# A change to a kernel

A Trainium2 kernel in Tile. Each change is traced through the code before it is run; then its result is given, and at the end why.

## The inputs

From the reference program:

~~~python
D_MODEL = 1024
BATCH = 1
SEQ = 2048
DEPTH = 1
BRANCH_WIDTH = D_MODEL // 2
N_BRANCH = 3
LN_EPS = 1e-5
RW_HEAD_DIM = 64
RW_HEADS = BRANCH_WIDTH // RW_HEAD_DIM
RW_DECAY_RANK = 64
RW_ICLR_RANK = 64
RW_GN_EPS = 64e-5
M2_HEAD_DIM = 64
M2_HEADS = BRANCH_WIDTH // M2_HEAD_DIM
M2_GROUPS = 2
M2_STATE = 128
M2_CONV = 4
M2_CHUNK = 128
M2_EPS = 1e-5
GLA_HEADS = 4
GLA_KEY_DIM = BRANCH_WIDTH // 2
GLA_VAL_DIM = BRANCH_WIDTH
GLA_GATE_RANK = 16
GLA_GATE_TAU = 16.0
GLA_CHUNK = 64
GLA_EPS = 1e-5
DEEPNORM_ALPHA = (2.0 * DEPTH) ** 0.25
DEEPNORM_BETA = (8.0 * DEPTH) ** -0.25
RW_SHIFT_WIDTH = 3 * BRANCH_WIDTH + RW_DECAY_RANK + RW_ICLR_RANK
M2_XBC_WIDTH = BRANCH_WIDTH + 2 * M2_GROUPS * M2_STATE
IN_SIZES = (RW_SHIFT_WIDTH, BRANCH_WIDTH,
            M2_XBC_WIDTH, M2_HEADS, BRANCH_WIDTH,
            GLA_KEY_DIM, GLA_KEY_DIM, GLA_VAL_DIM, GLA_GATE_RANK, BRANCH_WIDTH,
            N_BRANCH * D_MODEL)
IN_WIDTH = sum(IN_SIZES)
~~~

The reference program's inputs, by name, type and shape:

~~~text
x: float32 [1, 2048, 1024]
c: float32 [1, 1024]
ada_w: float32 [1, 1024, 3072]
ada_b: float32 [1, 3072]
w_in: float32 [1, 1024, 8344]
rw_mu: float32 [1, 1664]
rw_w0: float32 [1, 512]
rw_w_up: float32 [1, 64, 512]
rw_a0: float32 [1, 512]
rw_a_up: float32 [1, 64, 512]
rw_k_k: float32 [1, 512]
rw_k_a: float32 [1, 512]
rw_r_k: float32 [1, 8, 64]
rw_ln_g: float32 [1, 512]
rw_ln_b: float32 [1, 512]
m2_conv_w: float32 [1, 4, 1024]
m2_conv_b: float32 [1, 1024]
m2_dt_bias: float32 [1, 8]
m2_a_log: float32 [1, 8]
m2_d_skip: float32 [1, 8]
m2_norm_w: float32 [1, 512]
gla_gk_up: float32 [1, 16, 256]
gla_gk_b: float32 [1, 256]
gla_norm_w: float32 [1, 128]
w_branch: float32 [1, 3, 512, 1024]
w_out: float32 [1, 1024, 1024]
post_g: float32 [1, 1024]
post_b: float32 [1, 1024]
~~~

## The kernel

This version passes the check below. Parts that the changes do not touch are left out, as marked.

~~~python
from contextlib import contextmanager
import numpy as np
import concourse.bass as bass
from concourse import mybir
F32 = mybir.dt.float32
F32R = mybir.dt.float32r
U32 = mybir.dt.uint32
AF = mybir.ActivationFunctionType
ALU = mybir.AluOpType
AX = mybir.AxisListType
PSUM = bass.MemoryType.PSUM
P = 128
SEQ = 2048
D = 1024
T = 512
NQ = SEQ // T
KD = D // P
ALPHA = 2.0 ** 0.25
CH = 64
NCH = T // CH
NU = 4
RW_C = float(np.exp(-0.5))
_V = {}
# ... lines 24 to 29 left out
NVEC = _n
_C = {}
_n = 0
for _name, _cnt in (("ident", P), ("gmask", P), ("causal", P), ("bones", P), ("one", 1),
                    ("eps5", 1), ("epsgn", 1), ("epskk", 1), ("expkk", 1), ("m24", 1),
                    ("scan64", T), ("scan128", T), ("ones", P)):
    _C[_name] = _n
    _n += _cnt
NCON = _n
def consts():
    a = np.zeros((P, NCON), np.float32)
    def put(name, v):
        v = np.asarray(v, np.float32)
        a[:, _C[name]:_C[name] + v.shape[1]] = v
# ... lines 44 to 47 left out
    put("causal", i[:, None] <= i[None, :])
    put("bones", i[:, None] // 64 == i[None, :] // 64)
    put("one", np.ones((P, 1)))
    put("ones", np.ones((P, P)))
    t = np.arange(T)
    put("scan64", np.broadcast_to(t % CH != 0, (P, T)))
# ... lines 54 to 63 left out
SBUF_TAGS = {
    "wr": (K2, 4), "wh": (K2, 4), "wl": (K2, 4), "hTh": (K2, KD), "hTl": (K2, KD),
    "ar": (K4, 4), "bk": (K4, 4), "A": (K4, 8), "Tt": (K4, 2), "iN": (K4, 1), "iU": (K4, 1), "ld": (K4, 1),
    "v": (K2, 4), "k": (K2, 2), "y": (K2, 2), "G": (520, 1),
    "r": (K2, 1), "d": (K2, 1), "GI": (K2, 1), "ta": (K2, 1), "sq": (K2, 1), "kn": (K2, 1), "th": (K2, 1),
    "wm": (K2, 1), "sgo": (K2, 1), "p2": (K2, 1), "iX": (256, 1), "ysq": (K2, 1),
    "cA": (K2, 1), "cB": (K2, 1), "wn": (K2, 1), "SV": (K2, 2), "bt": (256, 2), "st": (K2, 2), "hs": (128, 8),
    "up": (K2, 2), "gu": (256, 1), "rs": (K2, 1),
}
PSUM_TAGS = {"mm": 2, "pA": 1, "pB": 1, "pC": 1, "pD": 2, "pE": 1}
DECAY, SOON, LATE, NEXT, STATS, TILE = 100, -100, 300, 80, 40, 40
BEFORE, GAP = 8, 6
def sb(g, tag, shape, dt=F32):
    n, bufs = SBUF_TAGS[tag]
    size = 1
    for x in shape[1:]:
        size *= x
    assert size <= n, (tag, shape)
    t = g.sp.tile([P, n], dt, name=tag, tag=tag, bufs=bufs)[0:shape[0], 0:size]
    if len(shape) == 3:
        t = t.rearrange("p (a b) -> p a b", a=shape[1])
    elif len(shape) == 4:
        t = t.rearrange("p (a b c) -> p a b c", a=shape[1], b=shape[2])
    return t
def small(g, tag, shape, bufs=2):
    return g.sp.tile(list(shape), F32, name=tag, tag=tag, bufs=bufs)
def pt(g, tag, shape=(P, T)):
    t = g.pp.tile([P, T], F32, name=tag, tag=tag, bufs=PSUM_TAGS[tag])
    size = 1
    for x in shape[1:]:
        size *= x
    t = t[0:shape[0], 0:size]
    if len(shape) == 3:
        t = t.rearrange("p (a b) -> p a b", a=shape[1])
    elif len(shape) == 4:
        t = t.rearrange("p (a b c) -> p a b c", a=shape[1], b=shape[2])
    return t
@contextmanager
def later(g, n):
    with g.tc.high_priority(-n):
        yield
TILES = {}
_cols = []
def _tile(key, first):
    TILES[key] = len(_cols)
    _cols.append(first)
# ... lines 110 to 126 left out
NTILE = len(_cols)
GV = 4232
PAIR = [(3200, 8, 0), (4744, 16, 32)]
def build(tc, A, out, dbg=None, nq=NQ):
    nc = tc.nc
    g = Ctx()
    g.tc, g.nc, g.A, g.nq = tc, nc, A, nq
    dbg = dbg or {}
    dram = tc.dram_tile
    g.y_dram = [dbg[f"y{b}"] if f"y{b}" in dbg else dram([512, SEQ], F32, name=f"yd{b}") for b in range(3)]
    g.acs_dram = dram([NQ, 8, T], F32, name="acsd")
    g.gate_dram = dram([1, D], F32, name="gated")
    g.gates_dram = dram([NQ, 24, P, T], F32, name="gatesd")
    with tc.tile_pool(name="base", bufs=1) as base, tc.tile_pool(name="sp", bufs=1) as sp, \
            tc.tile_pool(name="pp", bufs=1, space=PSUM) as pp:
        g.base, g.sp, g.pp = base, sp, pp
        vec = base.tile([P, NVEC], F32, name="vec")
        nc.sync.dma_start(vec, A["vec"])
        cs = base.tile([P, _C["scan64"]], F32, name="cs")
        nc.sync.dma_start(cs, A["con"][:, :_C["scan64"]])
        g.scan = [base.tile([P, T], F32, name=f"scan{n}") for n in (64, 128)]
        g.vec = vec
        g.v = lambda name, i=0: vec[:, _V[name] + i:_V[name] + i + 1]
        g.c = lambda name, n=1: cs[:, _C[name]:_C[name] + n]
        g.ident = g.c("ident", P)
        g.cmask = base.tile([P, P], U32, name="cmask")
        nc.vector.tensor_scalar(g.cmask, g.c("causal", P), 0.5, None, ALU.is_gt)
        g.ones = base.tile([P, P], F32R, name="onesr")
        ones = sb(g, "th", [P, P])
        nc.sync.dma_start(ones, A["con"][:, _C["ones"]:_C["ones"] + P])
        nc.scalar.copy(g.ones, ones)
        g.csil = base.tile([P, KD], F32, name="csil")
        srcs = []
        g.planned, g.gated = [0] * NQ, [0] * NQ
        for q in range(nq):
            srcs += m_weights(g, q) + r_weights(g, q)
        srcs += o_weights(g, nq)
        g.W = Weights(g, srcs, 3)
        xn = norm_x(g, 0)
        ada_begin(g)
        m = m_begin(g)
        for q in range(nq):
            m.hT = [], []
            for k in range(KD):
                if q == 0 and k % 2 == 0:
                    ada(g, k // 2)
                split_h(g, m, h[k] if q else norm_h(g, xn, k))
                gla_values(g, m, k, ("pA", "pB", "pC", "pE") if q else ("pB", "pC", "pD", "pD"))
            mamba_gla(g, m, q)
            if q == 0:
                r = r_begin(g, nq)
            r.hT = m.hT
            fill = Fill(g, r, q, ("r", "end"))
            rwkv(g, r, q, fill)
            if q + 1 < nq:
                xn, h = norm_x(g, q + 1), []
                for k in range(KD):
                    with later(g, TILE // 2 * k):
                        h.append(norm_h(g, xn, k))
            fill.rest()
        phase_o(g, out, nq)
def ada_tile(g, k, n, tag):
    w = sb(g, tag, [P, D])
    g.nc.sync.dma_start(w, g.A["ada_w"].rearrange("(k p) n -> k p n", p=P)[k][:, n * D:(n + 1) * D])
    return w
def ada_sum(g, k, w, acc):
    c = g.csil[:, k:k + 1]
    if k == 0:
        g.nc.vector.tensor_scalar(acc, w, c, None, ALU.mult)
    else:
        g.nc.vector.scalar_tensor_tensor(acc, w, c, acc, ALU.mult, ALU.add)
def ada_begin(g):
    nc = g.nc
    cv = g.vec[:, _V["c"]:_V["c"] + KD]
    th = sb(g, "p2", [P, KD])
    nc.scalar.activation(th, cv, AF.Tanh, scale=0.5)
    nc.vector.scalar_tensor_tensor(g.csil, th, 1.0, cv, ALU.add, ALU.mult)
    nc.vector.tensor_scalar(g.csil, g.csil, 0.5, None, ALU.mult)
    g.shift, g.scale1 = [], []
def ada(g, b):
# ... lines 207 to 209 left out
    N = 256
    row, acc = pt(g, "mm", [1, N]), sb(g, "ar", [P, N])
    for h in range(2):
        w = []
        for i, tag in enumerate(("A", "bk")):
            t = sb(g, tag, [P, KD // 2, N])
            nc.sync.dma_start(t, src[h][:, :, i * D + b * N:i * D + (b + 1) * N])
# ... lines 217 to 221 left out
    line = sb(g, "bt", [1, N])
    nc.scalar.copy(line, row)
    col = pt(g, "mm", [P, 2, 2])
    for i in range(2):
        nc.tensor.matmul(col[:, 0, i:i + 1], line[:, i * P:(i + 1) * P], g.c("one")[0:1], start=True, stop=True)
        nc.tensor.matmul(col[:, 1, i:i + 1], acc[:, i * P:(i + 1) * P], g.c("one"), start=True, stop=True)
    shift, scale1 = (g.base.tile([P, 2], F32, name=f"{n}{b}") for n in ("shift", "scale"))
    nc.vector.tensor_tensor(shift, col[:, 0], ab[:, 2 * b:2 * b + 2], ALU.add)
# ... lines 230 to 232 left out
def ada_gate(g):
# ... lines 234 to 236 left out
        ada_sum(g, k, ada_tile(g, k, 2, "A"), acc)
    gb = sb(g, "ld", [1, D])
    nc.sync.dma_start(gb, g.A["adabg"][None, :])
    for n in range(2):
        ns = slice(n * 512, (n + 1) * 512)
        ps = pt(g, "pB", [1, 512])
        nc.tensor.matmul(ps, g.c("one"), acc[:, ns], start=True, stop=True)
        nc.vector.scalar_tensor_tensor(gb[:, ns], ps, 1.0, gb[:, ns], ALU.add, ALU.add)
    nc.sync.dma_start(g.gate_dram, gb)
class Weights:
    def __init__(self, g, srcs, ahead):
        self.g, self.ahead = g, ahead
        self.srcs = [s[:, i:i + 512] for s in srcs for i in range(0, s.shape[1], 512)]
        self.packed = [s is g.A["w_pair"] for s in srcs for i in range(0, s.shape[1], 512)]
        self.i = 0
        self.ready = []
    def _fetch(self):
# ... lines 254 to 256 left out
        if self.packed[self.i - 1]:
            raw = sb(g, "wr", [P, KD, 64])
            nc.sync.dma_start(raw, src.rearrange("p (k n) -> p k n", k=KD))
            hi, lo = sb(g, "wh", [P, 4, P], F32R), sb(g, "wl", [P, 4, P], F32R)
            for i, t in enumerate((hi, lo)):
                split2(g, raw[:, 4 * i:4 * i + 4], t[:, :, 0:64], t[:, :, 64:128])
        else:
            hi, lo = sb(g, "wh", [P, 512], F32R), sb(g, "wl", [P, 512], F32R)
            load_split(g, src, hi, lo, "wr")
        self.ready.append((hi, lo))
    def fetch(self):
        while self.i < len(self.srcs) and len(self.ready) <= self.ahead:
            self._fetch()
    def next(self):
        self.fetch()
        return self.ready.pop(0)
def wtile(g, key):
    if key == "dtgk":
        return g.A["w_pair"]
    return g.A["w_gv"][key[1]] if key[0] == "gv" else g.A["w_in"][TILES[key]]
def proj(g, ps, hT):
    nc = g.nc
    hh, hl = hT
    for k in range(KD):
        if k % 4 == 0:
            wh, wl = g.W.next()
        a, b = (w[:, k % 4 * P:(k % 4 + 1) * P] for w in (wh, wl))
        nc.tensor.matmul(ps, a, hh[k], start=k == 0, stop=False)
        nc.tensor.matmul(ps, a, hl[k], start=False, stop=False)
        nc.tensor.matmul(ps, b, hh[k], start=False, stop=k == KD - 1)
def proj_pair(g, ps, hT):
    hh, hl = hT
    w = g.W.next()
    for k in range(KD):
        a = w[k // 4][:, k % 4]
        g.nc.tensor.matmul(ps, a, hh[k], start=k == 0, stop=False)
        g.nc.tensor.matmul(ps, a, hl[k], start=False, stop=k == KD - 1)
def split2(g, src, hi, lo):
    g.nc.scalar.copy(hi, src)
    g.nc.vector.tensor_tensor(lo, src, hi, ALU.subtract)
def colsum(g, ps, x, tags, start, stop):
    hi, lo = (sb(g, tag, [P, T], F32R) for tag in tags)
    split2(g, x, hi, lo)
    with later(g, TILE):
        g.nc.tensor.matmul(ps, g.ones, hi, start=start, stop=False)
        g.nc.tensor.matmul(ps, g.ones, lo, start=False, stop=stop)
def load_split(g, src, hi, lo, stage):
    raw = sb(g, stage, [P, src.shape[1]])
    g.nc.sync.dma_start(raw, src)
    split2(g, raw, hi, lo)
def norm_x(g, q):
    nc = g.nc
    xn = [sb(g, "A", [P, D]) for _ in range(T // P)]
    mv, rs = small(g, "omv", [P, 4, 2]), small(g, "ors", [P, 4])
    st = small(g, "ost", [P, 4, 2, 6], 1)
    for tb, x in enumerate(xn):
        nc.sync.dma_start(x, g.A["x"][q * T + tb * P:q * T + (tb + 1) * P, :])
        for i in range(2):
            nc.vector.bn_stats(st[:, tb, i], x[:, i * 512:(i + 1) * 512])
        nc.vector.bn_aggr(mv[:, tb], st[:, tb])
    nc.scalar.activation(rs, mv[:, :, 1], AF.Ln, bias=g.c("eps5"))
    nc.scalar.activation(rs, rs, AF.Exp, scale=-0.5)
    for tb, x in enumerate(xn):
        nc.vector.tensor_scalar(x, x, mv[:, tb, 0:1], rs[:, tb:tb + 1], ALU.subtract, ALU.mult)
    return xn
def norm_h(g, xn, k):
    nc = g.nc
    p = pt(g, ("pA", "pE")[k % 2])
    for tb in range(T // P):
        nc.tensor.transpose(p[:, tb * P:(tb + 1) * P], xn[tb][:, k * P:(k + 1) * P], g.ident)
    h = sb(g, KEYS[k], [P, T])
    nc.scalar.activation(h, p, AF.Identity, scale=g.scale1[k // 2][:, k % 2:k % 2 + 1],
                         bias=g.shift[k // 2][:, k % 2:k % 2 + 1])
    return h
def split_h(g, m, h):
    a, b = sb(g, "hTh", [P, T], F32R), sb(g, "hTl", [P, T], F32R)
    split2(g, h, a, b)
    m.hT[0].append(a)
    m.hT[1].append(b)
def mproj(g, hT):
    ps = pt(g, "mm")
    proj(g, ps, hT)
    return ps
def m_weights(g, q):
    keys = [("gv", k) for k in range(KD)] + ["dtgk"]
    keys += [("xbc", n) for n in (0, 1, 4, 6)]
    keys += [("z", 0), ("z", 1)]
    keys += [("xbc", n) for n in (2, 3, 5, 7)] + [("z", 2), ("z", 3)]
    keys += gate_keys(g, q, ("m", "g"))
    for hp in range(2):
        keys += [("gg", 2 * hp), ("gg", 2 * hp + 1)]
        for n in "qk":
            keys += gate_keys(g, q, ("m", n + str(hp))) + [("g" + n, hp)]
        keys += gate_keys(g, q, ("m", "e" + str(hp)))
    return [wtile(g, key) for key in keys]
def m_begin(g):
    nc, base = g.nc, g.base
    m = Ctx()
    m.cw = base.tile([P, 40], F32, name="cwh")
    nc.vector.tensor_scalar(m.cw, g.vec[:, _V["cw"]:_V["cw"] + 40], 0.5, None, ALU.mult)
    m.nw = base.tile([P, 5], F32, name="nwh")
    nc.vector.tensor_scalar(m.nw[:, 0:4], g.vec[:, _V["m2nw"]:_V["m2nw"] + 4], 0.5, None, ALU.mult)
    nc.vector.tensor_scalar(m.nw[:, 4:5], g.v("glanw"), 0.5, None, ALU.mult)
    m.gkup = sb(g, "gu", [48, 256])
    nc.sync.dma_start(m.gkup[32:48], g.A["gk_up"])
    m.ahead = base.tile([8, 1], F32, name="ahead")
    nc.scalar.activation(m.ahead, g.v("alog")[0:8], AF.Exp)
    nc.vector.tensor_scalar(m.ahead, m.ahead, -1.0, None, ALU.mult)
    m.halo = base.tile([P, 8, 3], F32, name="halo")
    nc.vector.memset(m.halo, 0.0)
    nc.sync.dma_start(g.scan[1], g.A["con"][:, _C["scan128"]:_C["scan128"] + T])
    m.state = [None, None]
    m.stbuf = [sb(g, "st", [P, 2, 4, 64]) for _ in range(2)]
    m.gstate = [None, None]
    return m
def mamba_gla(g, m, q):
    nc = g.nc
    m.att = []
    for i in range(2):
        a = sb(g, "A", [P, 4, P])
        nc.gpsimd.memset(a, 0.0)
        m.att.append(a)
    ps = pt(g, "mm")
    proj_pair(g, ps, m.hT)
    m.gkd, dt, x = sb(g, "wm", [48, T]), sb(g, "d", [8, T]), sb(g, "ysq", [48, T])
    nc.scalar.copy(x, ps[64:112])
    nc.vector.tensor_tensor(m.gkd[32:48], ps[32:48], x[32:48], ALU.add)
    nc.vector.scalar_tensor_tensor(dt, ps[0:8], g.v("dtb")[0:8], x[0:8], ALU.add, ALU.add)
    with later(g, DECAY):
        m_decays(g, m, q, dt)
    xs0 = sb(g, "bk", [P, 2, T])
    bc0 = sb(g, "ar", [P, 2, T])
    for n, o in ((0, xs0[:, 0]), (1, xs0[:, 1]), (4, bc0[:, 0]), (6, bc0[:, 1])):
        conv(g, m, n, o)
    if q == 0:
        ada_gate(g)
    mamba_group(g, m, q, 0, xs0, bc0)
    xs1 = sb(g, "bk", [P, 2, T])
    bc1 = sb(g, "ar", [P, 2, T])
    for n, o in ((2, xs1[:, 0]), (3, xs1[:, 1]), (5, bc1[:, 0]), (7, bc1[:, 1])):
        conv(g, m, n, o)
    mamba_group(g, m, q, 1, xs1, bc1)
    gates_ahead(g, m, q, ("m", "g"))
    for hp in range(2):
        gla(g, m, q, hp)
def m_decays(g, m, q, dt):
    nc = g.nc
    e, u, ln = (sb(g, tag, [8, T]) for tag in ("GI", "ta", "kn"))
    nc.scalar.activation(e, dt, AF.Abs)
    nc.scalar.activation(e, e, AF.Exp, scale=-1.0)
    nc.vector.tensor_scalar(u, e, 1.0, None, ALU.add)
    nc.scalar.activation(ln, u, AF.Ln)
    nc.vector.scalar_tensor_tensor(u, u, -1.0, e, ALU.add, ALU.subtract)
    nc.scalar.activation(e, ln, AF.Exp, scale=-1.0)
    nc.vector.tensor_tensor(u, u, e, ALU.mult)
    nc.vector.tensor_tensor(ln, ln, u, ALU.subtract)
    nc.vector.scalar_tensor_tensor(dt, dt, 0.0, ln, ALU.max, ALU.add)
    nc.vector.tensor_scalar(u, dt, m.ahead, None, ALU.mult)
    acs = sb(g, "ysq", [8, T])
    nc.vector.tensor_tensor_scan(acs, g.scan[1][0:8], u, 0.0, ALU.mult, ALU.add)
    nc.sync.dma_start(g.acs_dram[q], acs)
    p = pt(g, "pD", [P, 4, 2, 8])
    for b in range(4):
        nc.tensor.transpose(p[:, b, 0], dt[:, b * P:(b + 1) * P], g.ident[0:8, 0:8])
        nc.tensor.transpose(p[:, b, 1], acs[:, b * P:(b + 1) * P], g.ident[0:8, 0:8])
    m.tok = small(g, "tok", [P, 4, 2, 8])
    nc.vector.tensor_copy(m.tok, p)
def conv(g, m, i, o):
    nc = g.nc
    ps = mproj(g, m.hT)
    R = sb(g, "G", [P, T + 3])
    with later(g, SOON):
        nc.scalar.copy(R[:, 3:], ps)
        nc.scalar.activation(o, ps, AF.Identity, scale=m.cw[:, 24 + i:25 + i], bias=m.cw[:, 32 + i:33 + i])
    nc.vector.tensor_copy(R[:, 0:3], m.halo[:, i])
    nc.vector.tensor_copy(m.halo[:, i], R[:, T:T + 3])
    for j in range(3):
        nc.vector.scalar_tensor_tensor(o, R[:, j:j + T], m.cw[:, j * 8 + i:j * 8 + i + 1], o,
                                       ALU.mult, ALU.add)
    th = sb(g, "th", [P, T])
    nc.scalar.activation(th, o, AF.Tanh)
    nc.vector.scalar_tensor_tensor(o, th, 1.0, o, ALU.add, ALU.mult)
def silu2(g, m, o):
    ps = mproj(g, m.hT)
    th = sb(g, "th", [P, T])
    with later(g, SOON):
        g.nc.scalar.activation(th, ps, AF.Tanh, scale=0.5)
        g.nc.vector.scalar_tensor_tensor(o, th, 1.0, ps, ALU.add, ALU.mult)
def mamba_group(g, m, q, gr, xs, bc):
    nc = g.nc
# ... lines 447 to 460 left out
    for b in range(4):
# ... lines 462 to 473 left out
        nc.tensor.transpose(p1[:, 2 * P:3 * P], Bc[:, bs], g.ident)
        nc.tensor.matmul(p1[:, 3 * P:4 * P], Bc[:, bs], Cc[:, bs], start=True, stop=True)
        sv = sb(g, "SV", [P, 2, 4, 64])
        xdt, xe = sv[:, 0], sv[:, 1]
        nc.vector.tensor_tensor(xdt, p1[:, 0:256].rearrange("p (h x) -> p h x", h=4),
                                tdt[:, b, :, None].to_broadcast([P, 4, 64]), ALU.mult)
        bcb = sb(g, "iX", [P, 2, P])
        Bt, cbm = bcb[:, 0], bcb[:, 1]
        nc.scalar.copy(Bt, p1[:, 256:384])
        nc.vector.tensor_tensor(cbm, p1[:, 384:512], g.c("causal", P), ALU.mult)
        nc.vector.tensor_tensor(xe, xdt, de[:, :, None].to_broadcast([P, 4, 64]), ALU.mult)
# ... lines 485 to 489 left out
        st = m.state[gr]
        p2 = pt(g, "pD", [P, 2, 2, P])
        for h in range(4):
            nc.tensor.matmul(p2[64 * (h % 2):64 * (h % 2) + 64, 0, h // 2], xdt[:, h], att[:, h],
                             start=True, stop=True)
        if st is not None:
            for i in range(2):
                nc.tensor.matmul(p2[:, 1, i], st[:, i * P:(i + 1) * P], Cc[:, bs], start=True, stop=True)
            yo = sb(g, "bt", [P, 2, P])
            nc.vector.tensor_tensor(yo, p2[:, 1], ea[:, :, bs], ALU.mult)
            nc.vector.tensor_tensor(y[:, :, bs], p2[:, 0], yo, ALU.add)
        else:
            nc.scalar.copy(y[:, :, bs], p2[:, 0])
        p3 = pt(g, "pD", [P, 256])
        nc.tensor.matmul(p3, Bt, xe.rearrange("p h x -> p (h x)"), start=True, stop=True)
        ns = m.stbuf[gr][:, b % 2]
        nf = ns.rearrange("p h x -> p (h x)")
        if st is not None:
            nc.vector.tensor_tensor(ns, st.rearrange("p (h x) -> p h x", h=4),
                                    cd[:, :, None].to_broadcast([P, 4, 64]), ALU.mult)
            nc.vector.tensor_tensor(nf, nf, p3, ALU.add)
        else:
            nc.scalar.copy(nf, p3)
        m.state[gr] = nf
    pm = pt(g, "pD")
    for i in range(2):
        ti = 2 * gr + i
        nc.vector.scalar_tensor_tensor(y[:, i], xs[:, i], g.v("dskip", ti), y[:, i], ALU.mult, ALU.add)
        nc.vector.tensor_tensor(y[:, i], y[:, i], zg[:, i], ALU.mult)
        sq = sb(g, "sq", [P, T])
        nc.scalar.activation(sq, y[:, i], AF.Square)
        colsum(g, pm, sq, ("cB", "p2"), i == 0, i == 1)
    iv = sq
    nc.scalar.activation(iv, pm, AF.Ln, scale=0.25 / 256, bias=g.c("eps5"))
    nc.scalar.activation(iv, iv, AF.Exp, scale=-0.5)
    for i in range(2):
        ti = 2 * gr + i
        nc.vector.scalar_tensor_tensor(y[:, i], y[:, i], m.nw[:, ti:ti + 1], iv, ALU.mult, ALU.mult)
        nc.sync.dma_start(g.y_dram[1][ti * P:(ti + 1) * P, q * T:(q + 1) * T], y[:, i])
def gla_values(g, m, k, banks):
    nc = g.nc
    if k == 0:
        m.pv, m.vt = [pt(g, tag) for tag in banks], []
    wh, wl = g.W.next()
    for b, p in enumerate(m.pv):
        a, l = (h[k][:, b * P:(b + 1) * P] for h in m.hT)
        nc.tensor.matmul(p, a, wh, start=k == 0, stop=False)
        nc.tensor.matmul(p, a, wl, start=False, stop=False)
        nc.tensor.matmul(p, l, wh, start=False, stop=k == KD - 1)
    if k == KD - 1:
        for b, p in enumerate(m.pv):
            m.vt.append(sb(g, "v", [P, 4, P]))
            (nc.vector.tensor_copy if b % 2 else nc.scalar.copy)(m.vt[b].rearrange("p h x -> p (h x)"), p)
def gla(g, m, q, hp):
    nc = g.nc
    tau = 1.0 / 16.0
    f = lambda t: t.rearrange("p b l -> p (b l)")
    pg = pt(g, "pB")
    nc.tensor.matmul(pg, m.gkup[32:48, hp * P:(hp + 1) * P], m.gkd[32:48], start=True, stop=True)
    gb = g.v("gkb", hp)
    d1, d2, cs, E1 = (sb(g, tag, [P, 4, P]) for tag in ("d", "GI", "ta", "kn"))
    nc.scalar.activation(f(d1), pg, AF.Abs, bias=gb)
    nc.scalar.activation(d1, d1, AF.Exp, scale=-1.0)
    nc.scalar.activation(d1, d1, AF.Ln, bias=1.0)
    nc.vector.tensor_scalar(f(d2), pg, gb, 0.0, ALU.add, ALU.min)
    nc.vector.tensor_tensor(d2, d2, d1, ALU.subtract)
    nc.vector.tensor_tensor_scan(f(cs), g.scan[1], f(d2), 0.0, ALU.mult, ALU.add)
    nc.vector.tensor_tensor(d1, cs, cs[:, :, 63:64].to_broadcast([P, 4, P]), ALU.subtract)
    nc.vector.tensor_tensor(d2, cs, cs[:, :, 127:128].to_broadcast([P, 4, P]), ALU.subtract)
    nc.scalar.activation(E1, d1, AF.Exp, scale=tau)
    nc.scalar.activation(d1, d1, AF.Exp, scale=-tau)
    nc.scalar.activation(d2, d2, AF.Exp, scale=-tau)
    nc.scalar.activation(cs, cs, AF.Exp, scale=tau)
    dec = small(g, "gdec", [P, 4])
    nc.vector.tensor_copy(dec, cs[:, :, 127])
    sg = sb(g, "bk", [P, 2, T])
    for j in range(2):
        silu2(g, m, sg[:, j])
    gates_ahead(g, m, q, ("m", "q" + str(hp)))
    pq = mproj(g, m.hT)
    qg, qt = sb(g, "r", [P, T]), sb(g, "sgo", [P, T])
    with later(g, SOON):
        nc.vector.scalar_tensor_tensor(qg, pq, 0.125, f(cs), ALU.mult, ALU.mult)
        nc.vector.scalar_tensor_tensor(qt, pq, 0.125, f(E1), ALU.mult, ALU.mult)
    gates_ahead(g, m, q, ("m", "k" + str(hp)))
    pk = mproj(g, m.hT)
    gates_ahead(g, m, q, ("m", "e" + str(hp)))
    kt, ke = sb(g, "p2", [P, T]), sb(g, "iU", [P, T])
    with later(g, SOON):
        nc.vector.tensor_tensor(kt, pk, f(d1), ALU.mult)
        nc.vector.tensor_tensor(ke, pk, f(d2), ALU.mult)
    pk = pt(g, "pC", [P, 4, P])
    for b in range(4):
        nc.tensor.transpose(pk[:, b], ke[:, b * P:(b + 1) * P], g.ident)
    ket = sb(g, "cB", [P, 4, P])
    nc.scalar.copy(ket, pk)
    pa = [pt(g, tag, [P, 4, P]) for tag in ("pB", "pC")]
    for b in range(4):
        bs = slice(b * P, (b + 1) * P)
        for j in range(2):
            js = slice(64 * j, 64 * j + 64)
            nc.tensor.matmul(pa[j][:, b], kt[js, bs], qt[js, bs], start=True, stop=True)
    for j in range(2):
        nc.vector.copy_predicated(m.att[j], g.cmask[:, None, :].to_broadcast([P, 4, P]), pa[j])
    S = []
    cur = m.gstate[hp]
    pS = pt(g, "pE", [P, 4, P])
    for b in range(4):
        for j in range(2):
            nc.tensor.matmul(pS[64 * j:64 * j + 64, b], ket[:, b, 64 * j:64 * j + 64], m.vt[b][:, hp * 2 + j],
                             start=True, stop=True)
    for b in range(4):
        S.append(cur)
        ns = sb(g, "hs", [P, P])
        if cur is None:
            nc.scalar.copy(ns, pS[:, b])
        else:
            nc.vector.scalar_tensor_tensor(ns, cur, dec[:, b:b + 1], pS[:, b], ALU.mult, ALU.add)
        cur = ns
    m.gstate[hp] = cur
    pos = [pt(g, tag, [P, 4, P]) for tag in ("pB", "pC")]
    for j in range(2):
        for b in range(4):
            nc.tensor.matmul(pos[j][:, b], m.vt[b][:, hp * 2 + j], m.att[j][:, b], start=b == 0, stop=S[b] is None,
                             skip_group_check=True)
    for b in range(4):
        for j in range(2):
            js = slice(64 * j, 64 * j + 64)
            if S[b] is not None:
                nc.tensor.matmul(pos[j][:, b], S[b][js], qg[js, b * P:(b + 1) * P], start=False, stop=True,
                                 skip_group_check=True)
    os, iv = [], sb(g, "Tt", [P, 2, T])
    for j in range(2):
        po = pos[j]
        nc.scalar.activation(iv[:, j], f(po), AF.Square)
        o = sb(g, "y", [P, T])
        nc.vector.scalar_tensor_tensor(o, f(po), m.nw[:, 4:5], sg[:, j], ALU.mult, ALU.mult)
        pm = pt(g, ("pA", "pE")[j])
        colsum(g, pm, iv[:, j], (("SV", "p2"), ("th", "wn"))[j], True, True)
        os.append((o, pm))
    with later(g, TILE):
        for j, (o, pm) in enumerate(os):
            nc.scalar.activation(iv[:, j], pm, AF.Ln, scale=1.0 / P, bias=g.c("eps5"))
        nc.scalar.activation(iv, iv, AF.Exp, scale=-0.5)
        for j, (o, pm) in enumerate(os):
            h = hp * 2 + j
            nc.vector.tensor_tensor(o, o, iv[:, j], ALU.mult)
            nc.sync.dma_start(g.y_dram[2][h * P:(h + 1) * P, q * T:(q + 1) * T], o)
BORDER = (1, 2, 0)
HALF = 4
GATES = [(b, i) for i0 in range(0, KD, HALF) for b in BORDER for i in range(i0, i0 + HALF)]
AHEAD = {("r", "r0"): 1, ("r", "r1"): 1, ("r", "r2"): 1, ("r", "r3"): 1, ("r", "end"): 18, ("m", "e0"): 2}
def gate_keys(g, q, point):
    n = AHEAD.get(point, 0)
    at = g.planned[q]
    g.planned[q] += n
    return [("lg", b * 8 + i) for b, i in GATES[at:at + n]]
def gate_steps(g, m, q, n):
    nc = g.nc
    hh, hl = m.hT
    for _ in range(n):
        ps = pt(g, "mm")
        for k in range(KD):
            if k % 4 == 0:
                wh, wl = g.W.next()
            a, b = (w[:, k % 4 * P:(k % 4 + 1) * P] for w in (wh, wl))
            for i, (w, h) in enumerate(((a, hh), (a, hl), (b, hh))):
                nc.tensor.matmul(ps, w, h[k], start=k == 0 and i == 0, stop=k == KD - 1 and i == 2)
                yield
        t = sb(g, "th", [P, T])
        with later(g, SOON):
            nc.scalar.activation(t, ps, AF.Tanh, scale=0.5)
        nc.sync.dma_start(g.gates_dram[q, g.gated[q]], t)
        g.gated[q] += 1
def gates_ahead(g, m, q, point):
    for _ in gate_steps(g, m, q, AHEAD.get(point, 0)):
        pass
class Fill:
    def __init__(self, g, m, q, point):
        self.steps = gate_steps(g, m, q, AHEAD[point])
    def __call__(self, n):
        for _ in range(n):
            next(self.steps, None)
    def rest(self):
        for _ in self.steps:
            pass
def r_weights(g, q):
    keys = ["wdad"] + [("k", hp) for hp in range(NU)]
    for pts in ((("r", "r"),), (("v", "v"), ("g", "rg"))):
        for hp in range(NU):
            for point, key in pts:
                keys += gate_keys(g, q, ("r", point + str(hp))) + [(key, hp)]
    keys += gate_keys(g, q, ("r", "end"))
    return [wtile(g, key) for key in keys]
def r_begin(g, nq):
    nc, base = g.nc, g.base
    m = Ctx()
    v = g.vec
    nc.sync.dma_start(g.scan[0], g.A["con"][:, _C["scan64"]:_C["scan64"] + T])
    m.up = sb(g, "up", [P, 512], F32R), sb(g, "up", [P, 512], F32R)
    load_split(g, g.A["rw_up"], *m.up, "ysq")
    def vop(name, n, out, mul, add):
        t = base.tile([P, n], F32, name=out)
        nc.vector.tensor_scalar(t, v[:, _V[name]:_V[name] + n], mul, add, ALU.mult, ALU.add)
        return t
# ... lines 695 to 702 left out
    m.prev = base.tile([P, 13], F32, name="prev")
# ... lines 704 to 711 left out
def rwkv(g, m, q, fill):
    nc = g.nc
    wm = rw_mix(g, m, 12, "ysq")
    nc.scalar.activation(wm[0:64], wm[0:64], AF.Tanh)
    m.wm = sb(g, "wm", [P, T], F32R), sb(g, "wn", [P, T], F32R)
    split2(g, wm, *m.wm)
    sq = [sb(g, tag, [P, 2, T]) for tag in ("iN", "iU")]
    one = lambda i: sq[i // 2][:, i % 2]
    ks = []
    for i in range(NU):
# ... lines 722 to 724 left out
        if i == 2:
            rw_inverse_root(g, sq[0])
    hps = []
    for i, k in enumerate(ks):
        hps.append(rw_keys(g, m, q, i, (k, one(i)), str(i)))
        if i:
            rw_within(g, hps[i - 1])
        else:
            rw_length(g, one(3))
            rw_inverse_root(g, sq[1])
    rw_within(g, hps[-1])
    rw_inverse(g, m, q, hps)
    for i, h in enumerate(hps):
        rw_values(g, m, q, i, h, str(i))
    fill(BEFORE * 3 * KD)
    rw_merge(g, m, hps, fill)
    rw_norm(g, m, q, rw_chain(g, m, q, hps, fill))
def rw_mix(g, m, i, tag):
    nc = g.nc
    ps = mproj(g, m.hT)
    o = sb(g, tag, [P, T])
    mu = g.v("mu", i)
    with later(g, SOON):
        nc.scalar.activation(o, ps, AF.Copy, scale=m.mu1[:, i:i + 1])
        nc.vector.scalar_tensor_tensor(o[:, 1:T], ps[:, 0:T - 1], mu, o[:, 1:T], ALU.mult, ALU.add)
        nc.vector.scalar_tensor_tensor(o[:, 0:1], m.prev[:, i:i + 1], mu, o[:, 0:1], ALU.mult, ALU.add)
        nc.vector.tensor_copy(m.prev[:, i:i + 1], ps[:, T - 1:T])
    return o
def rw_raw_key(g, m, hp, sq):
    k = rw_mix(g, m, 4 + hp, ("k", "k", "y", "y")[hp])
    g.nc.scalar.activation(sq, k, AF.Square, scale=g.v("k_k", hp))
    return k
def rw_length(g, sq):
    pn = pt(g, "pD")
    g.nc.tensor.matmul(pn, g.c("bones", P), sq, start=True, stop=True)
    g.nc.scalar.activation(sq, pn, AF.Relu, bias=g.c("m24"))
def rw_inverse_root(g, sq):
    g.nc.scalar.activation(sq, sq, AF.Ln, scale=65536.0, bias=g.c("epskk"))
    g.nc.scalar.activation(sq, sq, AF.Exp, scale=-0.5, bias=g.c("expkk"))
def rw_keys(g, m, q, hp, ks, at):
    nc = g.nc
    h = Ctx()
    k, inv = ks
    cb = lambda t: t.rearrange("p (c t) -> p c t", c=NCH)
    col = lambda t: t[:, hp:hp + 1]
    pw, pa = pt(g, "pD"), pt(g, "pD")
    for n, (a, b) in enumerate(((0, 0), (0, 1), (1, 0))):
        for o, js in ((pw, slice(0, 64)), (pa, slice(64, 128))):
            nc.tensor.matmul(o, m.up[a][js, hp * P:(hp + 1) * P], m.wm[b][js], start=n == 0, stop=n == 2)
    cs = sb(g, "d", [P, T])
    nc.scalar.activation(cs, pw, AF.Tanh, scale=0.5, bias=col(m.w0h))
    nc.vector.tensor_scalar(cs, cs, 1.0, None, ALU.add)
    nc.vector.tensor_tensor_scan(cs, g.scan[0], cs, 0.0, ALU.mult, ALU.add)
    G = sb(g, "G", [P, NCH, CH + 1])
    nc.gpsimd.memset(G[:, :, 0:1], 1.0)
    nc.scalar.activation(G[:, :, 1:], cb(cs), AF.Exp, scale=-0.5 * RW_C)
    GI = sb(g, "GI", [P, T])
    nc.scalar.activation(GI, cs, AF.Exp, scale=0.5 * RW_C)
    h.gc = small(g, "gc", [P, NCH], 4)
    nc.vector.tensor_copy(h.gc, G[:, :, CH])
    ta = sb(g, "ta", [P, T])
    nc.scalar.activation(ta, pa, AF.Tanh, scale=0.5, bias=col(m.a0h))
# ... lines 787 to 793 left out
    nc.vector.tensor_scalar(ta, ta, col(m.kah), col(m.kab), ALU.mult, ALU.add)
    nc.vector.tensor_tensor(k, k, ta, ALU.mult)
    nc.vector.tensor_tensor(h.bk[:, :, 1], cb(k), cb(GI), ALU.mult)
    gates_ahead(g, m, q, ("r", "r" + at))
    r = rw_mix(g, m, hp, "r")
    nc.vector.tensor_tensor(h.ar[:, :, 1], cb(r), G[:, :, 1:], ALU.mult)
    nc.vector.scalar_tensor_tensor(k, r, col(m.rkh), k, ALU.mult, ALU.mult)
    h.rk = k
    return h
def rw_within(g, h):
    nc = g.nc
    h.A = [sb(g, "A", [P, NCH, P]) for _ in range(2)]
    p = [[pt(g, tag, [P, 4, P]) for tag in tags] for tags in (("pA", "pB"), ("pC", "pE"))]
    for c in range(NCH):
        for j in range(2):
            js = slice(64 * j, 64 * j + 64)
            nc.tensor.matmul(p[c // 4][j][:, c % 4], h.bk[js, c].rearrange("p x t -> p (x t)"),
                             h.ar[js, c].rearrange("p x t -> p (x t)"), start=True, stop=True)
    for i in range(2):
        for j in range(2):
            nc.vector.tensor_tensor(h.A[j][:, 4 * i:4 * i + 4], p[i][j],
                                    g.c("gmask", P)[:, None, :].to_broadcast([P, 4, P]), ALU.mult)
def rw_values(g, m, q, hp, h, at):
    nc = g.nc
    gates_ahead(g, m, q, ("r", "v" + at))
    h.v = rw_mix(g, m, 8 + hp, "v")
    pb = pt(g, "pA")
    nc.tensor.matmul(pb, g.c("bones", P), h.rk, start=True, stop=True)
    p2 = sb(g, "p2", [P, T])
    nc.vector.tensor_tensor(p2, pb, h.v, ALU.mult)
    gates_ahead(g, m, q, ("r", "g" + at))
    pg = mproj(g, m.hT)
    th = sb(g, "th", [P, T])
    nc.scalar.activation(th, pg, AF.Tanh, scale=0.5)
    sg = sb(g, "sgo", [P, T])
    nc.vector.scalar_tensor_tensor(sg, th, 1.0, pg, ALU.add, ALU.mult)
    nc.vector.scalar_tensor_tensor(p2, p2, m.lnb[:, hp:hp + 1], sg, ALU.add, ALU.mult)
    nc.sync.dma_start(m.sd[q * NU + hp, 0], sg)
    nc.sync.dma_start(m.sd[q * NU + hp, 1], p2)
def rw_inverse(g, m, ui, hps):
    nc = g.nc
    NH = 2 * NU
    nl = NH * NCH * 2
    view = lambda d: d[ui].rearrange("(b h c) (r t) -> r h c b t", h=NH, c=NCH, b=2, r=32)
    ud, td = view(m.ud), view(m.td)
    N = sb(g, "iN", [nl, 32, 32])
    for i, h in enumerate(hps):
        for j in range(2):
            hd = 2 * i + j
            nc.sync.dma_start(m.nd[ui, hd], h.A[j][0:64])
            for b in range(2):
                ln = (b * NH + hd) * NCH
                rows = slice(32 * b, 32 * b + 32)
                nc.sync.dma_start(N[ln:ln + NCH], m.nd[ui, hd, rows, :, rows].rearrange("r c t -> c r t"))
    U = sb(g, "iU", [nl, 32, 32])
# ... lines 849 to 857 left out
    V = sb(g, "iN", [nl, 32, 32])
# ... lines 859 to 869 left out
def rw_merge(g, m, hps, fill):
    nc = g.nc
    X = []
    for n in range(NU // 2):
# ... lines 874 to 876 left out
        for i in range(2):
            for c in range(NCH):
                for j in range(2):
                    nc.tensor.matmul(px[64 * j + 32:64 * j + 64, i, c], hps[2 * n + i].A[j][0:32, c, 32:64],
                                     T11[:, (2 * i + j) * NCH + c], start=True, stop=True)
        X.append(sb(g, ("kn", "d")[n], [P, 2, NCH, 32]))
        for j in range(2):
            rs = slice(64 * j + 32, 64 * j + 64)
            (nc.vector.tensor_copy if j else nc.scalar.copy)(X[n][rs], px[rs])
        fill(GAP)
    for n, Tt in enumerate(m.Tt):
        p = pt(g, ("pA", "pB")[n], [P, 2, NCH, 32])
        for i in range(2):
            for c in range(NCH):
                for j in range(2):
                    rs = slice(64 * j + 32, 64 * j + 64)
                    nc.tensor.matmul(p[64 * j:64 * j + 32, i, c], X[n][rs, i, c], Tt[rs, i, c, 32:64],
                                     start=True, stop=True)
        for j in range(2):
            rs = slice(64 * j, 64 * j + 32)
            (nc.vector.tensor_copy if j else nc.scalar.copy)(Tt[rs, :, :, 32:64], p[rs])
        fill(GAP)
def rw_chain(g, m, q, hps, fill):
    nc = g.nc
    S = m.state
    gc = small(g, "gcu", [P, NU, NCH])
    for i, h in enumerate(hps):
        nc.gpsimd.tensor_copy(gc[:, i], h.gc)
    pairs = [(i, h, j, slice(64 * j, 64 * j + 64)) for i, h in enumerate(hps) for j in range(2)]
    Tt = lambda i, js, c: m.Tt[i // 2][js, i % 2, c]
    SV, bt, P1, bank, ys = {}, {}, {}, {}, []
    def turn(c):
        if c % 2 == 0:
            pv = pt(g, "pD", [P, NU, P])
            for i, h in enumerate(hps):
                nc.tensor.transpose(pv[:, i], h.v[:, c * CH:(c + 2) * CH], g.ident)
            sv = sb(g, ("iN", "iU")[c // 2 % 2], [P, 2, NU, P])
            nc.scalar.copy(sv[64:128, 0], pv[0:64])
            nc.scalar.copy(sv[64:128, 1], pv[64:128])
            SV[c], SV[c + 1] = sv[:, 0], sv[:, 1]
        pb = pt(g, "pD", [P, NU, P])
        for i, h in enumerate(hps):
            nc.tensor.transpose(pb[:, i], h.bk[:, c].rearrange("p x t -> p (x t)"), g.ident)
        bt[c] = sb(g, "SV", [P, NU, P])
        nc.scalar.copy(bt[c], pb)
    def stateless(c):
        bank[c] = pt(g, ("pA", "pB")[c % 2], [P, 2, NU, CH])
        for i, h, j, js in pairs:
            nc.tensor.matmul(bank[c][js, 0, i], h.A[j][64:128, c, 0:64], SV[c][64:128, i, js],
                             start=i == 0, stop=True, skip_group_check=True)
        P1[c] = sb(g, "bt", [P, NU, CH])
        nc.scalar.copy(P1[c], bank[c][:, 0])
    turn(0)
    fill(GAP)
    stateless(0)
    for c in range(NCH):
# ... lines 933 to 936 left out
        if c % 2 == 0:
            y, py = sb(g, ("y", "y", "cA", "cB")[c // 2], [P, NU, P]), pt(g, "pE", [P, 2, NU, CH])
            ys.append(y)
        if S is not None:
            for i, h, j, js in pairs:
                nc.tensor.matmul(now[js, 0, i], h.ar[js, c, 0], S[js, i], start=i == 0, stop=True,
                                 skip_group_check=True)
            for i, h, j, js in pairs:
                nc.tensor.matmul(py[js, c % 2, i], h.ar[js, c, 1], S[js, i], start=i == 0 and c % 2 == 0,
                                 stop=False, skip_group_check=True)
            nc.vector.tensor_tensor(P1[c], now[:, 0], P1[c], ALU.add)
            fill(GAP)
        pu = bank[c][:, 1]
        for i, h, j, js in pairs:
            nc.tensor.matmul(pu[js, i], Tt(i, js, c), P1[c][js, i], start=False, stop=True, skip_group_check=True)
        for j in range(2):
            js = slice(64 * j, 64 * j + 64)
            (nc.vector.tensor_copy if j else nc.scalar.copy)(SV[c][0:64, :, js], pu[js])
        if c + 1 < NCH:
            stateless(c + 1)
        fill(GAP)
        for i, h, j, js in pairs:
            nc.tensor.matmul(now[js, 1, i], bt[c][:, i, js], SV[c][:, i, js], start=i == 0 and S is None,
                             stop=True, skip_group_check=True)
        for i, h, j, js in pairs:
            nc.tensor.matmul(py[js, c % 2, i], h.A[j][:, c, 64:128], SV[c][:, i, js],
                             start=i == 0 and S is None, stop=True, skip_group_check=True)
        if c % 2:
            for j in range(2):
                for n in range(2):
                    nc.scalar.copy(y[64 * n:64 * n + 64, :, 64 * j:64 * j + 64], py[64 * j:64 * j + 64, n])
        Sn = m.stbuf[:, c % 2]
        gb = gc[:, :, c:c + 1].to_broadcast([P, NU, CH])
        if S is None:
            nc.vector.tensor_tensor(Sn, now[:, 1], gb, ALU.mult)
        else:
            nc.vector.tensor_tensor(Sn, now[:, 1], S, ALU.add)
            nc.vector.tensor_tensor(Sn, Sn, gb, ALU.mult)
        S = Sn
    m.state = S
    return ys
def rw_norm(g, m, q, ys):
# ... lines 979 to 982 left out
    wide = lambda a: a[:, :, None].to_broadcast([P, ng, CH])
    for n, y in enumerate(ys):
        y8 = groups(y)
        nc.vector.reduce_sum(st[:, 0, n], y8, axis=AX.X)
        nc.vector.scalar_tensor_tensor(y8, wide(st[:, 0, n]), -1.0 / 64, y8, ALU.mult, ALU.add)
        sq = sb(g, "ysq", [P, ng, CH])
        nc.scalar.activation(sq, y8, AF.Square)
        nc.vector.reduce_sum(st[:, 1, n], sq, axis=AX.X)
# ... lines 991 to 1002 left out
        o = sb(g, ("ysq", "p2")[n % 2], [P, NU, P])
# ... lines 1004 to 1007 left out
KEYS = ("d", "GI", "ta", "kn", "r", "sq", "G", "sgo")
STAGE = ("SV", "wn", "SV", "rs")
def o_weights(g, nq):
    srcs = []
    for q in range(nq):
        assert g.planned[q] == len(GATES)
        srcs += [g.A["w_branch"][b * 8 + i] for b, i in GATES]
        for n in range(2):
            if n == 0 or q < nq - 1:
                srcs += [g.A["w_out"][n, k] for k in range(KD // 2)]
    return srcs
# ... lines 1019 to 1024 left out
                t = sb(g, "A", [P, 2, T], F32R)
# ... lines 1026 to 1096 left out
            def column(tb, k, w1, w2):
                mh, ml = (mg[k][:, i, tb * P:(tb + 1) * P] for i in range(2))
                nc.tensor.matmul(po[tb], mh, w1, start=k == 0, stop=False)
                nc.tensor.matmul(po[tb], mh, w2, start=False, stop=False)
                nc.tensor.matmul(po[tb], ml, w1, start=False, stop=k == KD - 1)
# ... lines 1102 to 1110 left out
                t = sb(g, ("th", "ysq")[tb % 2], [P, T])
# ... lines 1112 to 1138 left out
    def put(name, v):
        vec[:v.shape[0], _V[name]:_V[name] + v.shape[1]] = v
# ... lines 1141 to 1157 left out
    for c0, n, at in PAIR:
# ... lines 1159 to 1177 left out
def kernel(**inputs):
# ... lines 1179 to 1183 left out
    A = {k: nc.dram_tensor("in_" + k, v.shape, mybir.dt.from_np(v.dtype), kind="ExternalInput").ap()
         for k, v in arrays.items()}
    out = nc.dram_tensor("out_0_dram", (SEQ, D), F32, kind="ExternalOutput").ap()
# ... lines 1187 to 1191 left out
~~~

## The check

Each version is built for the chip and then run in the instruction-level simulator with its race detector on. The run must end, and the outputs must be finite and agree with the reference within bounds. A version can fail by a data race, a semaphore race, a deadlock, NaN or inf, wrong values, a read of memory that it has not written, or a refusal by the build. The simulator fills memory that was never written with NaN and refuses most reads of bytes that still belong to an earlier tile. Tile gives a tile its slot at its first write; tiles of one tag take their slots in the order in which the code first writes them, while other ready work may be reordered; a deadlock over slots is found when the kernel is built.

## Change 1, to the kernel above

~~~diff
--- before.py
+++ after.py
@@ -155,6 +155,8 @@
         ones = sb(g, "th", [P, P])
         nc.sync.dma_start(ones, A["con"][:, _C["ones"]:_C["ones"] + P])
         nc.scalar.copy(g.ones, ones)
+        g.bones = base.tile([P, P], F32R, name="bonesr")
+        nc.scalar.copy(g.bones, g.c("bones", P))
         g.csil = base.tile([P, KD], F32, name="csil")
         srcs = []
         g.planned, g.gated = [0] * NQ, [0] * NQ
@@ -294,12 +296,13 @@
 def split2(g, src, hi, lo):
     g.nc.scalar.copy(hi, src)
     g.nc.vector.tensor_tensor(lo, src, hi, ALU.subtract)
-def colsum(g, ps, x, tags, start, stop):
+def colsum(g, ps, x, tags, start, stop, ones=None):
+    ones = g.ones if ones is None else ones
     hi, lo = (sb(g, tag, [P, T], F32R) for tag in tags)
     split2(g, x, hi, lo)
     with later(g, TILE):
-        g.nc.tensor.matmul(ps, g.ones, hi, start=start, stop=False)
-        g.nc.tensor.matmul(ps, g.ones, lo, start=False, stop=stop)
+        g.nc.tensor.matmul(ps, ones, hi, start=start, stop=False)
+        g.nc.tensor.matmul(ps, ones, lo, start=False, stop=stop)
 def load_split(g, src, hi, lo, stage):
     raw = sb(g, stage, [P, src.shape[1]])
     g.nc.sync.dma_start(raw, src)
@@ -357,8 +360,10 @@
     m.nw = base.tile([P, 5], F32, name="nwh")
     nc.vector.tensor_scalar(m.nw[:, 0:4], g.vec[:, _V["m2nw"]:_V["m2nw"] + 4], 0.5, None, ALU.mult)
     nc.vector.tensor_scalar(m.nw[:, 4:5], g.v("glanw"), 0.5, None, ALU.mult)
-    m.gkup = sb(g, "gu", [48, 256])
-    nc.sync.dma_start(m.gkup[32:48], g.A["gk_up"])
+    m.gkup = [base.tile([48, 256], F32R, name="gkup") for _ in range(2)]
+    gu = sb(g, "gu", [48, 256])
+    nc.sync.dma_start(gu[32:48], g.A["gk_up"])
+    split2(g, gu[32:48], *(t[32:48] for t in m.gkup))
     m.ahead = base.tile([8, 1], F32, name="ahead")
     nc.scalar.activation(m.ahead, g.v("alog")[0:8], AF.Exp)
     nc.vector.tensor_scalar(m.ahead, m.ahead, -1.0, None, ALU.mult)
@@ -378,9 +383,11 @@
         m.att.append(a)
     ps = pt(g, "mm")
     proj_pair(g, ps, m.hT)
-    m.gkd, dt, x = sb(g, "wm", [48, T]), sb(g, "d", [8, T]), sb(g, "ysq", [48, T])
+    m.gkd = sb(g, "wm", [48, T], F32R), sb(g, "wn", [48, T], F32R)
+    dt, x = sb(g, "d", [8, T]), sb(g, "ysq", [48, T])
     nc.scalar.copy(x, ps[64:112])
-    nc.vector.tensor_tensor(m.gkd[32:48], ps[32:48], x[32:48], ALU.add)
+    nc.vector.tensor_tensor(x[32:48], ps[32:48], x[32:48], ALU.add)
+    split2(g, x[32:48], *(t[32:48] for t in m.gkd))
     nc.vector.scalar_tensor_tensor(dt, ps[0:8], g.v("dtb")[0:8], x[0:8], ALU.add, ALU.add)
     with later(g, DECAY):
         m_decays(g, m, q, dt)
@@ -545,7 +552,8 @@
     tau = 1.0 / 16.0
     f = lambda t: t.rearrange("p b l -> p (b l)")
     pg = pt(g, "pB")
-    nc.tensor.matmul(pg, m.gkup[32:48, hp * P:(hp + 1) * P], m.gkd[32:48], start=True, stop=True)
+    for n, (a, b) in enumerate(((0, 0), (0, 1), (1, 0))):
+        nc.tensor.matmul(pg, m.gkup[a][32:48, hp * P:(hp + 1) * P], m.gkd[b][32:48], start=n == 0, stop=n == 2)
     gb = g.v("gkb", hp)
     d1, d2, cs, E1 = (sb(g, tag, [P, 4, P]) for tag in ("d", "GI", "ta", "kn"))
     nc.scalar.activation(f(d1), pg, AF.Abs, bias=gb)
@@ -625,7 +633,7 @@
         o = sb(g, "y", [P, T])
         nc.vector.scalar_tensor_tensor(o, f(po), m.nw[:, 4:5], sg[:, j], ALU.mult, ALU.mult)
         pm = pt(g, ("pA", "pE")[j])
-        colsum(g, pm, iv[:, j], (("SV", "p2"), ("th", "wn"))[j], True, True)
+        colsum(g, pm, iv[:, j], (("SV", "p2"), ("th", "SV"))[j], True, True)
         os.append((o, pm))
     with later(g, TILE):
         for j, (o, pm) in enumerate(os):
@@ -756,7 +764,7 @@
     return k
 def rw_length(g, sq):
     pn = pt(g, "pD")
-    g.nc.tensor.matmul(pn, g.c("bones", P), sq, start=True, stop=True)
+    colsum(g, pn, sq, ("SV", "SV"), True, True, g.bones)
     g.nc.scalar.activation(sq, pn, AF.Relu, bias=g.c("m24"))
 def rw_inverse_root(g, sq):
     g.nc.scalar.activation(sq, sq, AF.Ln, scale=65536.0, bias=g.c("epskk"))
@@ -818,7 +826,7 @@
     gates_ahead(g, m, q, ("r", "v" + at))
     h.v = rw_mix(g, m, 8 + hp, "v")
     pb = pt(g, "pA")
-    nc.tensor.matmul(pb, g.c("bones", P), h.rk, start=True, stop=True)
+    colsum(g, pb, h.rk, ("cA", "cB"), True, True, g.bones)
     p2 = sb(g, "p2", [P, T])
     nc.vector.tensor_tensor(p2, pb, h.v, ALU.mult)
     gates_ahead(g, m, q, ("r", "g" + at))
~~~

### Trace

1. Hunks in order.
   - build: new `bonesr`, a [P, P] F32R base tile of 512 B per partition, filled by a ScalarE copy of constant `bones`.
   - colsum: an optional stationary operand `ones`.
   - m_begin: `m.gkup` becomes two F32R [48, 256] tiles from pool `base`, both with `name="gkup"`. Tag "gu" becomes the fp32 staging tile, and `split2` runs on rows 32:48.
   - mamba_gla: `m.gkd` becomes a pair on tags "wm" and "wn". The sum goes into `x` ("ysq") and is then split.
   - gla: three matmuls into `pg` (pB). The second colsum's low part moves from "wn" to "SV".
   - rw_length: colsum on tags ("SV", "SV") into pD.
   - rw_values: colsum on ("cA", "cB") into pA.

2. bonesr. `cs` is loaded by DMA up to column `_C["scan64"]`, and "bones" lies before that column, so `nc.scalar.copy(g.bones, g.c("bones", P))` reads written bytes. The values are 0 and 1, so rounding to F32R loses nothing. The name occurs once. This closes with the `cs` DMA.

3. colsum. Does the new parameter disturb old callers? With `ones=None` the line `ones = g.ones if ones is None else ones` restores the old operand. Both matmuls have F32R operands and fp32 PSUM output. Old calls are unchanged.

4. m_begin, staging. `gu` is written in rows 32:48 by the `gk_up` DMA, and split2 reads `gu[32:48]`, the same 16 rows. Both outputs are `t[32:48]`, so they start at the same partition as the input. All bytes read are written.

5. m_begin, slots. `m.gkup = [base.tile([48, 256], F32R, name="gkup") for _ in range(2)]` gives no tag. The pool is `tc.tile_pool(name="base", bufs=1)`. Which tag do the two tiles get?
   - The default tag is the tile's name. It is taken from the variable when none is passed, and tiles of one call site in a loop then share it.
   - In the unchanged kernel, `g.scan = [base.tile([P, T], F32, name=f"scan{n}") for n in (64, 128)]` makes two tiles at one call site, with different explicit names. Both live to the end of the q loop: `g.scan[1]` is read in m_decays and gla, and `g.scan[0]` in rw_keys, for every q. That version builds with bufs=1, so the explicit name decides the tag rather than the call site or the variable.
   - `shift, scale1 = (... name=f"{n}{b}" ...)` follows the same pattern of distinct names.
   - Here both names are the string "gkup", so both tiles share one tag with one slot.

6. m_begin, order of first writes. split2 runs two instructions:
   - `g.nc.scalar.copy(hi, src)` is the first write of gkup[0] and takes the only slot.
   - `g.nc.vector.tensor_tensor(lo, src, hi, ALU.subtract)` is the first write of gkup[1] and needs a slot of tag "gkup".

   The slot is freed by the release of gkup[0], which depends on all its accessors. Those include this same subtract, which reads `hi`, and the gla matmuls with `a == 0`: two per hp, for hp 0 and 1, in every q from 0 to 3. The subtract therefore waits for a release that waits for the subtract. Could reordering help? No order places an instruction after the release of a tile that it reads itself. Even without that read, the gla group at q = 0 reads gkup[0], gkup[0], gkup[1]. The last needs gkup[1] written, while gkup[0] is still owed reads at hp = 1. The cycle is certain.

7. Would a space total matter? Growth is 512 B for bonesr and 1 KiB or 2 KiB for gkup, which is small. Shapes in "wn" [48, T] and "SV" [P, T] fit K2-sized tags, as existing [P, T] uses of "wn" and "SV" do.

8. mamba_gla. `nc.scalar.copy(x, ps[64:112])` fills x rows 0:48. The VectorE sum `x[32:48]` takes one PSUM input and one SBUF input, which is legal. It updates x in place elementwise. split2 then reads x[32:48] into `wm` and `wn` rows 32:48. The dt line reads x[0:8], which the sum leaves alone. m_decays later first-writes `acs` in "ysq" (one slot). All of x's readers precede it in code and none depends on acs, so this closes.

9. "wn" lifetime. gkd's low part holds the one "wn" slot until gla's last pg matmul at hp = 1. Does anything between ask for "wn"? The former user, gla's second colsum at hp = 0, now names ("th", "SV"). The next printed request is `m.wm` in rwkv, after gla(hp=1). The changed tag tuple closes it.

10. "SV" in gla. The first colsum's high part takes one of two slots and the second's low part the other. Each is read only by its own matmuls on pA and pE. Mamba's `sv` tiles come earlier and depend on nothing here. rw_length takes two "SV" slots for hi and lo together, both freed by the two pD matmuls. The Relu then overwrites `sq` after both split reads. This closes by dataflow.

11. gla matmuls. K = 16 rows at 32:48 on both operands, with start at n = 0 and stop at n = 2. The products are hi·hi, hi·lo and lo·hi, consistent with a split product. Every operand is F32R.

12. rw_values. "cA" and "cB" each have one slot and are released by the two pA matmuls per hp. The printed chain first writes them as `ys` for c = 4 and c = 6, after all rw_values calls, and mamba's colsum use of "cB" and gla's `ket` come before. `h.rk` is read by split2 and nothing overwrites it in between. Some uses in left-out parts of rw_keys and rw_norm are unseen and not judged.

13. Weighing. The split arithmetic, partition starts and scratch tags hold in the printed lines. The one fault is the pair of live base tiles under a single name in a one-buffer pool. It arises on every schedule, at the first split2 in m_begin, before any value could be wrong. The forecast is that the build finds a slot deadlock on tag "gkup".

Verdict before the run: it deadlocks (chance of passing: 4 in 100).

### Result

The version deadlocked.

~~~text
DeadlockException: Deadlock detected!
Tile gkup_126 (needed by I-130, InstTensorTensor from kernel.py::298) is waiting for a slot of tag 'gkup' (without tag= or offset=, a tile's tag is its name) of pool 'base' (bufs=1); all of that tag's slots are held by gkup_125.
Tile G_2592 (needed by I-2593, InstMemset from kernel.py::787) is waiting for a slot of tag 'G' (without tag= or offset=, a tile's tag is its name) of pool 'sp' (bufs=1); all of that tag's slots are held by G_2467.
Tile mm_1749 (needed by I-1756, InstMatmult from kernel.py::665) is waiting for a slot of tag 'mm' (without tag= or offset=, a tile's tag is its name) of pool 'pp' (bufs=2); all of that tag's slots are held by mm_1671, mm_1712.
Tile wh_1768 (needed by I-1772, InstTensorCopy from kernel.py::297) is waiting for a slot of tag 'wh' (without tag= or offset=, a tile's tag is its name) of pool 'sp' (bufs=4); all of that tag's slots are held by wh_1690, wh_1713, wh_1731, wh_1750.
Tile wr_1957 (needed by I-1958, InstDMACopy from kernel.py::308) is waiting for a slot of tag 'wr' (without tag= or offset=, a tile's tag is its name) of pool 'sp' (bufs=4); all of that tag's slots are held by wr_1770, wr_1792, wr_1810, wr_1939.
If the tiles on a line above must be live at the same time, raise bufs= for their tag or give some of them another tag.
  line 1195, in kernel: with tile.TileContext(nc) as tc:
~~~

## Trying a fix

Steps 5 and 6 of the trace found this fault: `gkup_126`, needed by I-130, the subtract of `split2`, waits for the only slot of tag 'gkup' in pool 'base', which `gkup_125` holds. Each of the two tiles needs a name of its own.

~~~diff
--- before.py
+++ after.py
@@ -361,5 +361,5 @@
     nc.vector.tensor_scalar(m.nw[:, 0:4], g.vec[:, _V["m2nw"]:_V["m2nw"] + 4], 0.5, None, ALU.mult)
     nc.vector.tensor_scalar(m.nw[:, 4:5], g.v("glanw"), 0.5, None, ALU.mult)
-    m.gkup = [base.tile([48, 256], F32R, name="gkup") for _ in range(2)]
+    m.gkup = [base.tile([48, 256], F32R, name=f"gkup{n}") for n in range(2)]
     gu = sb(g, "gu", [48, 256])
     nc.sync.dma_start(gu[32:48], g.A["gk_up"])
~~~

The names `gkup0` and `gkup1` give two tags with one slot each, so the subtract no longer waits for a tile that it reads. The message's lines on G, mm, wh and wr probably follow from the blocked gla matmuls. The second tag adds 1 KiB per partition, so the space total is a risk, as is a hidden cycle over "SV", "cA" or "cB" in lines left out. Both seem smaller than the chance of a pass. Chance of passing: 80 in 100.

The patched version passed the check.

The run confirms the cause: with `gkup0` and `gkup1` the build ends and the check passes; the patched version was not run on a chip. The patch cures the fault, adds no order and gives up nothing of the change. The try's "Each of the two tiles needs a name of its own" is too strict: separate `tag=` values, or two slots for the one tag, would also serve. In "the subtract no longer waits for a tile that it reads", only the wait for the release is gone; the wait for the copy that writes it stays. The hidden cycle named as a risk was a guess at left-out lines, and none appeared.

## Why change 1 failed

The deciding rule is in the message: without `tag=` or `offset=`, a tile's tag is its name, and tiles of one tag share that tag's slots, here one. Before the change `m.gkup` was a single tile on tag "gu", which has one slot in `SBUF_TAGS`, so no second live tile asked for it. `g.scan` keeps two live tiles in the same pool through distinct names.

On a chip. The build stops while the instructions are being ordered, so no program exists and nothing reaches a chip.

The trace in hindsight. The forecast was right, and by the real cause. Step 5 found the shared tag and step 6 the cycle.

Step 9 is false in "until gla's last pg matmul at hp = 1". The order is (0, 0), (0, 1), (1, 0), so the last matmul reads `m.gkd[0]`. The "wn" half is last read by the second of the three.

Step 10 is false in "Each is read only by its own matmuls". The first colsum's "SV" tile is `hi`, which the subtract in `split2` also reads.

Step 12 is loose in "first writes them as `ys` for c = 4 and c = 6". Those tiles are made there, but their first writes are the copies under `if c % 2`, at c = 5 and c = 7. That is still after all `rw_values` calls.

Step 12 left uses of "cA" and "cB" in unprinted lines unjudged. The patched version keeps all the "SV", "wn", "cA" and "cB" changes, so the build and simulator accept them. The trace named no second fault, and the run showed none.

To carry over. When one tile becomes two or more that are live together, such as a hi/lo pair, check that each tile gets its own name or tag, or that their shared tag has a slot for each. Where a tag has one slot, two live tiles of that tag cannot both be placed, least of all when the second's first write reads the first.
